# A change to a kernel

A Trainium2 kernel in raw Bass. Each change is traced through the code before it is run; then its result is given, and at the end why.

## The inputs

From the reference program:

~~~python
D_MODEL = 1024
BATCH = 1
SEQ = 256
DEPTH = 2
N_A_LAYERS = DEPTH // 2
N_B_LAYERS = DEPTH - N_A_LAYERS
M_HEADS = 4
M_DV = D_MODEL // M_HEADS
M_DK = M_DV // 2
M_CHUNK = 64
GATE_CAP = 15.0
M_QK_W = M_HEADS * M_DK
M_V_W = M_HEADS * M_DV
M_IN_COLS = 2 * M_QK_W + 2 * M_V_W + 2 * M_HEADS
M_SPLITS = [M_QK_W, 2 * M_QK_W, 2 * M_QK_W + M_V_W, 2 * M_QK_W + 2 * M_V_W, 2 * M_QK_W + 2 * M_V_W + M_HEADS]
A_HEAD_DIM = 64
A_Q_HEADS = D_MODEL // A_HEAD_DIM
A_KV_HEADS = 4
A_GROUP = A_Q_HEADS // A_KV_HEADS
WINDOW = 128
ROPE_DIM = A_HEAD_DIM // 4
ROPE_THETA = 500000.0
D_FF = 4 * D_MODEL
PLE_DIM = 256
LN_EPS = 1e-5
DEEPNORM_ALPHA = (2 * DEPTH) ** 0.25
DEEPNORM_BETA = (8 * DEPTH) ** -0.25
DEPTH_2 = 1
HEAD_DIM = 64
N_HEADS_NSA = 8
N_KV_NSA = 2
GROUP_NSA = N_HEADS_NSA // N_KV_NSA
N_HEADS_FOX = 8
MIX_WIDTH = (N_HEADS_NSA + N_HEADS_FOX) * HEAD_DIM
NSA_Q_W = N_HEADS_NSA * HEAD_DIM
NSA_KV_W = N_KV_NSA * HEAD_DIM
FOX_W = N_HEADS_FOX * HEAD_DIM
D_PLE = 256
def setup_inputs(seed=0):
    out = dict(first_inputs(seed))
    for name, value in second_inputs(seed + 1).items():
        if name != "x":
            out[name + "_2"] = value
    return out
def setup_inputs(seed=0):
    import zlib
    import numpy as np
    out = dict(_drawn_inputs(seed))
    spreads = {}
    factors = {'a_b_igate': 58.458,
     'a_head_norm_g': 8.0,
     'kv_b': 4.555,
     'b_b_q': 8.0,
     'b_sinks': 8.0,
     'ple_b_gate': 8.0,
     'ffn1_norm_2': 2.808,
     'q_norm_nsa_2': 4.938,
     'k_norm_cmp_2': 30.547,
     'k_norm_slc_2': 8.0,
     'k_norm_win_2': 8.0,
     'cmp_pos_k_2': 8.0,
     'cmp_pos_v_2': 25.809,
     'q_norm_fox_2': 4.44,
     'k_norm_fox_2': 3.766,
     'ffn2_norm_2': 4.224,
     'ple_gate_norm_2': 28.662,
     'ple_norm_2': 12.147,
     'out_norm_nsa_2': 3.624,
     'out_norm_fox_2': 3.8}
    for name, (base, spread) in spreads.items():
        noise = np.random.default_rng([zlib.crc32(name.encode()), seed]).standard_normal(out[name].shape)
        drawn = base * np.exp(spread * noise) if base else spread * noise
        out[name] = jnp.asarray(drawn.astype(out[name].dtype))
    for name, factor in factors.items():
        out[name] = (out[name] * factor).astype(out[name].dtype)
    return out
~~~

## The kernel

This version passes the check below. Parts that the changes do not touch are left out, as marked.

~~~python
import math
from contextlib import ExitStack
import numpy as np
import concourse.bass as bass
from concourse import mybir
F32 = mybir.dt.float32
F32R = mybir.dt.float32r
BF16 = mybir.dt.bfloat16
I32 = mybir.dt.int32
ALU = mybir.AluOpType
ACT = mybir.ActivationFunctionType
AX = mybir.AxisListType
P = 128
# ... lines 14 to 17 left out
BANK = 512
# ... lines 19 to 34 left out
N_CMP = (SEQ - CMP_BLOCK) // CMP_STRIDE + 1
# ... lines 36 to 39 left out
class Signal:
    def __init__(self, sem):
        self.sem, self.total = sem, 0
class Chain:
    def __init__(self, eng, steps):
        self.eng, self.steps = eng, steps
# ... lines 46 to 70 left out
def plan_weights(a):
# ... lines 72 to 75 left out
    def cols(w, n0, n1):
# ... lines 77 to 86 left out
    def mlp(up, down, hid, width):
# ... lines 88 to 90 left out
        def piece_down(c):
            cols(down[c * width:(c + 1) * width, :], 0, D)
# ... lines 93 to 99 left out
    def ple(gate, proj):
        cols(proj, 0, D)
        early.append(len(loads))
        for c in range(2):
            cols(gate, c * BANK, (c + 1) * BANK)
# ... lines 105 to 121 left out
    cols(a["b_w_q"][0], 512, 1024)
# ... lines 123 to 129 left out
    cols(a["w_in_2"][0], 512, 1024)
    cols(a["w_in_2"][0], 0, 512)
# ... lines 132 to 140 left out
    for n0 in (1816, 2328):
        cols(a["w_in_2"][0], n0, n0 + BANK)
# ... lines 143 to 147 left out
    slot_of, after, last, usual = [], [], None, []
# ... lines 149 to 161 left out
def parts_of(K, n):
    if K.slot_of[n] is None:
# ... lines 164 to 172 left out
    out, at = [], 0
# ... lines 174 to 197 left out
def split_high(K, act, n):
    if n < len(K.loads):
        act.wait_ge(K.slot_loaded[n % SLOTS], 16 * sum(len(K.loads[m]) for m in range(n % SLOTS, n + 1, SLOTS)))
        if K.part_after[n] is not None:
# ... lines 202 to 215 left out
def split_half_high(K, act, n, j):
    if n < len(K.loads) and half_of(load_size(K, n), j):
# ... lines 218 to 220 left out
        elif n == 0 or lo == 0:
            act.wait_ge(K.slot_loaded[n % SLOTS], 16 * sum(len(K.loads[m]) for m in range(n % SLOTS, n + 1, SLOTS)))
            if K.part_after[n] is not None:
# ... lines 224 to 235 left out
def weights_here(K, pe, n, half=1):
# ... lines 237 to 247 left out
    return K.nc.tensor.matmul(out, x[1], w[0], start=False, stop=stop)
# ... lines 249 to 275 left out
def up_rows(K, pe, c, q, first):
    nc = K.nc
    for half in range(2):
        w = [joined(x, KT // 2, BANK) for x in parts_of(K, first + half)]
        tiles = [(k, half * KT // 2 + k, j) for k in range(KT // 2) for j in range(2)]
        cols = lambda j: slice((2 * q + j) * P, (2 * q + j + 1) * P)
        for k, kk, j in tiles:
            if k % 2 == 0 and j == 0:
                weights_here(K, pe, first + half, k // 2)
            nc.tensor.matmul(K.psum[:, rows_bank(q, j), :].rearrange("p (a n) -> p a n", a=2), w[0][:, k, cols(j)],
                             K.xT_both[:, :, kk, :], start=kk == 0, stop=False)
        for k, kk, j in tiles:
            mm = nc.tensor.matmul(K.psum[:, rows_bank(q, j), 0:SEQ], w[1][:, k, cols(j)], K.xT[0][:, kk, :],
# ... lines 289 to 291 left out
        elif half == 1:
            mm.then_inc(K.filled.sem, 1)
def gated_bank(q, g):
    return 6 - 2 * q + g
def gated_rows(K, pe, q, first):
    nc = K.nc
    cols = slice(q * P, (q + 1) * P)
    for half in range(2):
# ... lines 300 to 302 left out
        for k, kk, g in tiles:
            nc.tensor.matmul(K.psum[:, gated_bank(q, g), :].rearrange("p (a n) -> p a n", a=2), w[0][:, k, g, cols],
                             K.xT_both[:, :, kk, :], start=kk == 0, stop=False)
        for k, kk, g in tiles:
            mm = nc.tensor.matmul(K.psum[:, gated_bank(q, g), 0:SEQ], w[1][:, k, g, cols], K.xT[0][:, kk, :],
# ... lines 308 to 310 left out
        elif half == 1:
            mm.then_inc(K.filled.sem, 1)
def feed_forward(K, count, width, gated, tail, embedding=False, rows={}):
# ... lines 314 to 321 left out
    fill0, act0, hid0 = K.filled.total, K.act_took.total, K.hidden_ready.total
# ... lines 323 to 338 left out
    K.filled.total += count
# ... lines 340 to 345 left out
    emb_load, emb_fill0, emb_took0 = K.next_load, K.filled.total, K.act_took.total
    if embedding:
        K.filled.total += 2 * TT - 1
# ... lines 349 to 371 left out
    def up_ready(eng, c, t):
        if t == 0:
            eng.wait_ge(K.filled.sem, fill0 + c + 1)
# ... lines 375 to 414 left out
    def _(pe):
        def up(c, t):
# ... lines 417 to 435 left out
            for half in range(2):
# ... lines 437 to 440 left out
                elif half == 1:
                    mm.then_inc(K.filled.sem, 1)
# ... lines 443 to 481 left out
        def embedding_piece(t, h):
# ... lines 483 to 491 left out
            mm.then_inc(K.load_used if i == 2 * TT - 1 else K.filled.sem, 1)
# ... lines 493 to 531 left out
    def _(act):
# ... lines 533 to 582 left out
        def own(step, *args):
            if step == "copy":
# ... lines 585 to 588 left out
                else:
                    act.wait_ge(K.filled.sem, emb_fill0 + i + 1)
# ... lines 591 to 594 left out
    def _(dve):
        for step, *args in steps():
            if step == "split":
                split_ahead(K, dve, "dve", *args)
            elif step == "hidden":
# ... lines 600 to 609 left out
                if gated and c >= 1:
                    both = hid[:, c % 2, t, 0:BANK]
                    if c >= 3:
                        dve.wait_ge(K.rows_high.sem, rhigh0 + TT * (c - 3) + t + 1)
                    nc.vector.tensor_tensor(both.rearrange("p (g n) -> p g n", g=2), gated_rows_halves(t)[0],
# ... lines 615 to 619 left out
                    nc.vector.tensor_tensor(both[:, 0:SEQ], both[:, 0:SEQ], row[:, :],
# ... lines 621 to 662 left out
class Tail:
    def __init__(self, K, kind, ready, order, gain=None, shift=None, step=None, column=None, lead=None, ready_x=False,
                 by_rstd=False):
        self.by_rstd = by_rstd
        self.ready_x, self.order = ready_x, order
        self.K, self.kind, self.ready, self.lead = K, kind, ready, lead
        self.gain, self.shift, self.step, self.column = gain, shift, step, column
        self.scaled = column is not None
        self.marks, self.row_loads = {}, list(K.row_loads)
        self.region, K.region = K.region, None
        self.stat0, self.rstd0 = K.stat_ready.total, K.rstd_ready.total
        self.rows0, self.square0 = K.rows_ready.total, K.square_ready.total
        self.turned0, self.high0, self.low0 = K.turned.total, K.high_turned.total, K.low_turned.total
        self.lead_load = K.next_load
        if kind == "layer":
            K.stat_ready.total += TT
            K.rows_ready.total += 2 * TT
        if kind == "root":
            K.rows_ready.total += 2 * TT if step is not None else 0
            K.square_ready.total += 2 * TT
        if kind != "plain":
            K.rstd_ready.total += TT
        K.turned.total += 2 * TT
        K.high_turned.total += 2 * TT
        K.low_turned.total += 2 * TT
        K.led = lead is not None
    def rows(self, eng, t, h):
        if self.kind == "layer" or self.step is not None:
# ... lines 691 to 699 left out
        K, nc = self.K, self.K.nc
# ... lines 701 to 766 left out
        K, nc = self.K, self.K.nc
# ... lines 768 to 788 left out
    def pe(self, pe, own=None):
        K, nc = self.K, self.K.nc
        for step, *args in self.order[0]():
# ... lines 792 to 801 left out
            elif step == "lead":
# ... lines 803 to 808 left out
                if half == 1:
                    mm.then_inc(K.filled.sem, 1)
# ... lines 811 to 813 left out
        K, nc = self.K, self.K.nc
# ... lines 815 to 833 left out
        at = first - h * KT // 2
        return self.K.psum[:, 4 + 2 * t + h, at * P:(at + n) * P].rearrange("p (k n) -> p k n", k=n)
    def scale(self, first):
        return self.K.cols[:, self.column + first:self.column + first + 1] if self.scaled else 1.0
# ... lines 838 to 1244 left out
def rotate_both(K, ch, x, table=1, done=None):
    nc = K.nc
    n = x.shape[2]
    at = table * TT * HALF
# ... lines 1249 to 1258 left out
    if done is None:
        ch.do(last)
    else:
        last.then_inc(done.sem, 1)
def taken_in(K, c, t):
    return {0: [(K.uqa[:, t, 512:640], 0, 128), (K.uqa[:, t, 768:896], 128, 256), (K.uqa[:, t, 640:768], 256, 384),
                (K.uv2[:, t, VSL:VWN], 384, 512)],
            1: [(K.uqa[:, t, 0:512], 0, 512)],
            2: [(K.uqa[:, t, 896:1024], 0, 128), (K.uv2[:, t, VWN:VF], 128, 280), (K.uv2[:, t, FL:VW], 280, 288)],
            3: [(K.uqf[:, t, 0:512], 0, 512)],
# ... lines 1269 to 1275 stand in the diff
        self.sc0, self.ms0, self.pr0 = K.scores_ready.total, K.masked_scores.total, K.probs_ready.total
        self.kp0, self.tu0 = K.probs_kept.total, K.probs_turned.total
# ... lines 1278 to 1284 stand in the diff
        K.mask_written.total += sum(self.filled)
        for signal in (K.scores_ready, K.masked_scores, K.probs_ready, K.probs_turned, K.values_ready):
            signal.total += self.n
        K.probs_kept.total += self.kept(self.n)
        K.act_turned.total += sum(by_act)
        K.dve_turned.total += self.n - sum(by_act)
        K.group_out.total += len(groups)
    def kept(self, i):
        return sum(1 for u in self.units[:i] if u["keep"] is not None)
    def tiles(self, u):
        return [(s, min(P, u["size"] - s)) for s in range(0, u["size"], P)]
    def copied(self, eng, i):
        if self.by_act[i]:
            eng.wait_ge(self.K.act_turned.sem, self.ac0 + sum(self.by_act[:i + 1]))
# ... lines 1299 to 1305 stand in the diff
        for pair in range(4):
            u = self.units[i + pair]
            nc.tensor.matmul(K.psum[:, self.banks[i], pair * n:(pair + 1) * n], u["q"], u["k"], start=pair == 0,
                             stop=False, skip_group_check=True)
        mask = self.units[i]["mask"][1].unsqueeze(1).broadcast_to([P, N_Q, N_CMP])
        nc.tensor.matmul(K.psum[:, self.banks[i], 0:4 * n], K.ident16[:, :], mask, start=False, stop=True,
                         skip_group_check=True).then_inc(K.scores_ready.sem, 4)
    def joint_maximum(self, dve, ch, i):
        K, nc, n = self.K, self.K.nc, 8 * N_CMP
        by_head = lambda x: x.rearrange("p (h n) -> p h n", n=N_CMP)
        dve.wait_ge(K.scores_ready.sem, self.sc0 + i + 4)
        scores, top = by_head(K.psum[:, self.banks[i], 0:n]), K.neg_max[:, 2 * i:2 * i + 8]
        ch.do(nc.vector.tensor_reduce(top, scores, AX.X, ALU.max, negate=True))
        dve.wait_ge(K.probs_turned.sem, self.tu0 + i)
        nc.vector.tensor_tensor(by_head(K.cmp_probs[:, :]), scores, top.unsqueeze(2).broadcast_to([P, 8, N_CMP]),
                                ALU.add).then_inc(K.masked_scores.sem, 4)
    def joint_keep(self, dve, ch, i):
        K, nc = self.K, self.K.nc
        probs = K.cmp_probs[:, :].rearrange("p (h n) -> p h n", n=N_CMP)
        dve.wait_ge(K.probs_ready.sem, self.pr0 + i + 4)
        ch.do(nc.vector.tensor_reduce(K.sums[:, 2 * i:2 * i + 8], probs, AX.X, ALU.add))
# ... lines 1327 to 1333 stand in the diff
        for n, u in enumerate(two):
            if self.filled[i + n]:
                pe.wait_ge(K.mask_written.sem, self.mw0 + sum(self.filled[:i + n + 1]))
            elif self.prior[i + n] is not None:
                pe.wait_ge(K.probs_ready.sem, self.pr0 + self.prior[i + n] + 1)
# ... lines 1339 to 1345 stand in the diff
        for n, u in enumerate(two):
            if self.filled[i + n]:
                continue
            out = self.pair(i + n)
            if u["size"] == P and u["fill"] is not None:
                whole = K.psum[:, self.banks[i + n], :].rearrange("p (a n) -> p a n", a=2)
                nc.tensor.matmul(whole[:, :, P:SEQ], K.ident16[:, :],
                                 K.window16[:, 0:P].unsqueeze(1).broadcast_to([P, 2, P]), start=False, stop=False,
                                 skip_group_check=True)
            if u["bias"] is not None:
# ... lines 1356 to 1359 left out
            nc.tensor.matmul(out[:, :, lo:lo + w], K.ident16[:, :], mask.unsqueeze(1).broadcast_to([P, 2, w]),
                             start=False, stop=True, skip_group_check=True).then_inc(K.scores_ready.sem, 1)
    def turn(self, pe, i):
        K, nc, u = self.K, self.K.nc, self.units[i]
        if u["joint"]:
            pe.wait_ge(K.probs_kept.sem, self.kp0 + self.kept(i) + 4)
            self.copied(pe, i - 1)
            nc.tensor.transpose(K.psum[0:8 * N_CMP, self.turn_bank, 0:P], K.cmp_probs[:, :],
# ... lines 1368 to 1370 left out
        if u["keep"] is not None:
# ... lines 1372 to 1374 left out
        for a in range(2):
            for j, (s, w) in enumerate(self.tiles(u)):
                tr = nc.tensor.transpose(K.psum[0:w, self.turn_bank, (2 * a + j) * P:(2 * a + j + 1) * P],
                                         self.probs[:, i % 3, a, s:s + w], K.ident[:, :])
        tr.then_inc(K.probs_turned.sem, 1)
    def values(self, pe, i):
        K, nc, u = self.K, self.K.nc, self.units[i]
        if u["joint"]:
            self.copied(pe, i + 3)
            pe.wait_ge(K.group_out.sem, self.og0 + i // 4)
            nc.tensor.matmul(K.psum[:, self.value_bank, :], self.probsT[i % self.depth][0:8 * N_CMP, 0:P],
# ... lines 1386 to 1391 left out
        for n in (i, i + 1):
            u = self.units[n]
            for a in range(2):
                at = u["cols"][a] % 8 * HD
                for j in range(len(tiles)):
                    for q in range(0, P, 32):
                        col = (2 * a + j) * P + q
                        mm = nc.tensor.matmul(K.psum[q:q + 32, self.value_bank, at:at + HD],
                                              self.probsT[n % self.depth][:, col:col + 32], u["v"][a][j], start=(j == 0),
                                              stop=(j == len(tiles) - 1))
        mm.then_inc(K.values_ready.sem, 2)
    def turned_values(self, pe, i, taken):
        K, nc, two = self.K, self.K.nc, self.units[i:i + 2]
# ... lines 1405 to 1407 left out
        tiles, t = self.tiles(two[0]), i // 2 % 2
        out = K.psum[:, self.value_bank, :].rearrange("p (a q) -> p a q", a=2)[:, :, t * P:(t + 1) * P]
        for j in range(len(tiles)):
            for n, u in enumerate(two):
                probs = self.probsT[(i + n) % self.depth].rearrange("p (a j q) -> p a j q", a=2, j=2)
                mm = nc.tensor.matmul(out[n * HD:(n + 1) * HD, :, :], u["v"][0][j], probs[:, :, j, :],
                                      start=t == 0, stop=j == len(tiles) - 1, skip_group_check=True)
        mm.then_inc(K.values_ready.sem, 2)
    def copy(self, eng, i):
        K, nc, u = self.K, self.K.nc, self.units[i]
# ... lines 1418 to 1420 left out
        if u["joint"]:
            nc.scalar.activation(self.probsT[i % self.depth][0:8 * N_CMP, 0:P], K.psum[0:8 * N_CMP, self.turn_bank, 0:P],
                                 ACT.Copy).then_inc(K.act_turned.sem, 4)
            return
        w = min(P, u["size"])
        if u["size"] > P:
            src, dst = K.psum[:, self.turn_bank, :], self.probsT[i % self.depth]
        else:
            src, dst = [z.rearrange("p (a j q) -> p a j q", a=2, j=2)[:, :, 0, :]
                        for z in (K.psum[0:w, self.turn_bank, :], self.probsT[i % self.depth][0:w, :])]
        if self.by_act[i]:
            nc.scalar.activation(dst, src, ACT.Copy).then_inc(K.act_turned.sem, 1)
        else:
            nc.vector.tensor_copy(dst, src).then_inc(K.dve_turned.sem, 1)
    def exponentials(self, act, i):
        K, nc, u = self.K, self.K.nc, self.units[i]
        if u["joint"]:
            act.wait_ge(K.masked_scores.sem, self.ms0 + i + 4)
            nc.scalar.activation(K.cmp_probs[:, :], K.cmp_probs[:, :], ACT.Exp).then_inc(K.probs_ready.sem, 4)
            return
        act.wait_ge(K.masked_scores.sem, self.ms0 + i + 1)
        if i >= 3:
            act.wait_ge(K.probs_turned.sem, self.tu0 + i - 2)
        for a in range(2):
            e = nc.scalar.activation(self.probs[:, i % 3, a, 0:u["size"]], self.pair(i)[:, a, :], ACT.Exp,
                                     bias=K.neg_max[:, u["cols"][a]:u["cols"][a] + 1],
                                     accum_out=K.sums[:, u["cols"][a]:u["cols"][a] + 1])
        e.then_inc(K.probs_ready.sem, 1)
    def fill(self, act, i):
        K, nc, u = self.K, self.K.nc, self.units[i]
        act.wait_ge(K.probs_ready.sem, self.pr0 + self.prior[i] + 1)
        nc.scalar.activation(self.pair(i), u["fill"].unsqueeze(1).broadcast_to([P, 2, u["size"]]),
                             ACT.Copy).then_inc(K.mask_written.sem, 1)
    def maximum(self, dve, ch, i):
        K, nc, u = self.K, self.K.nc, self.units[i]
        if u["joint"]:
            self.joint_maximum(dve, ch, i)
            return
        dve.wait_ge(K.scores_ready.sem, self.sc0 + i + 1)
        first, second = u["cols"]
        top = K.neg_max[:, first:second + 1:second - first]
        m = nc.vector.tensor_reduce(top, self.pair(i), AX.X, ALU.max, negate=True)
        if u["sink"] is not None:
            ch.do(m)
            h = u["sink"]
            m = nc.vector.tensor_tensor(top, top, K.neg_sinks[:, h:h + 3:2], ALU.min)
        m.then_inc(K.masked_scores.sem, 1)
    def sink_logit(self, dve, p):
        K, nc = self.K, self.K.nc
        dve.wait_ge(K.masked_scores.sem, self.ms0 + 2 * p + 2)
        g = p // 2
        nc.vector.tensor_tensor(K.sink_share[:, 4 * p:4 * p + 4], K.neg_max[:, 4 * p:4 * p + 4],
                                K.neg_sinks[:, 4 * g:4 * g + 4], ALU.subtract).then_inc(K.sink_logits.sem, 1)
    def sink_exponential(self, act, p):
        K, nc = self.K, self.K.nc
# ... lines 1476 to 1478 left out
    def scale(self, dve, ch, p):
        K, nc = self.K, self.K.nc
# ... lines 1481 to 1485 left out
        for i in (2 * p, 2 * p + 1):
            u = self.units[i]
            for a, col in enumerate(u["cols"]):
                probs = self.probs[:, i % 3, a, 0:u["size"]]
                m = nc.vector.tensor_scalar(probs, probs, K.sums[:, col:col + 1], None, ALU.mult)
            m.then_inc(K.probs_kept.sem, 1)
    def keep(self, dve, ch, i):
        if self.units[i]["joint"]:
            self.joint_keep(dve, ch, i)
    def shares_of(self, dve, ch, g):
        K, nc = self.K, self.K.nc
        dve.wait_ge(K.probs_ready.sem, self.pr0 + 4 * g + 4)
        if self.units[4 * g]["joint"]:
# ... lines 1499 to 1501 left out
        if self.groups[g]["gate"] is not None:
            ch.do(nc.vector.tensor_tensor(K.recip[:, :], K.recip[:, :], self.groups[g]["gate"], ALU.mult))
    def group(self, dve, ch, g):
        K, nc = self.K, self.K.nc
        dve.wait_ge(K.values_ready.sem, self.va0 + 4 * g + 4)
        out = K.psum[:, self.value_bank, :].rearrange("p (h d) -> p h d", d=HD)
        z = self.groups[g]["z"]
        r = K.recip[:, :].unsqueeze(2).broadcast_to([P, 8, HD])
        z = z.rearrange("p (h d) -> p h d", d=HD)
        if not self.groups[g]["add"]:
            nc.vector.tensor_tensor(z, out, r, ALU.mult).then_inc(K.group_out.sem, 1)
            dve.wait_ge(K.group_out.sem, self.og0 + g + 1)
        else:
# ... lines 1515 to 1518 left out
            dve.wait_ge(K.z_added.sem, self.za0 + sum(x["add"] for x in self.groups[:g + 1]))
class Input:
    def __init__(self, K, src, buf):
        self.K, self.src, self.buf = K, src, buf
        self.turned0, self.high0, self.low0 = K.input_turned.total, K.input_high.total, K.input_low.total
        for signal in (K.input_turned, K.input_high, K.input_low):
            signal.total += PLE // P
        K.p_loads += 1
        self.loads = K.p_loads
    def sp(self, sp):
        K = self.K
        sp.dma_start(self.buf[:, :, :], self.src.rearrange("(t p) d -> p t d", p=P)).then_inc(K.p_loaded, 16)
    def pe(self, pe):
        K, nc = self.K, self.K.nc
# ... lines 1533 to 1541 left out
        K, nc = self.K, self.K.nc
# ... lines 1543 to 1546 left out
        K, nc = self.K, self.K.nc
# ... lines 1548 to 1551 left out
class OutProduct:
    def __init__(self, K, first, stat=None):
        self.K, self.first, self.sums0 = K, first, K.sums_ready.total
        self.stat = stat or stationary(K.xT)
        K.sums_ready.total += 3
# ... lines 1557 to 1562 left out
        K, n = self.K, self.first + load
# ... lines 1564 to 1575 left out
        K, n = self.K, self.first + load
# ... lines 1577 to 1589 left out
        K, n = self.K, self.first + load
# ... lines 1591 to 1602 left out
def sink_mixer(K, a, tail):
# ... lines 1604 to 1606 left out
    led, K.led = K.led, False
# ... lines 1608 to 1613 left out
    filled0, took0 = K.filled.total, K.dve_took.total
    K.filled.total += 3
# ... lines 1616 to 1623 left out
    units = []
    for g in range(4):
        for t in range(TT):
            for half in range(2):
                size = (t + 1) * P
                rows = slice(half * HD, (half + 1) * HD)
                units.append(dict(q=[K.attT1[rows, pair, t * P:(t + 1) * P] for pair in (2 * g, 2 * g + 1)],
                                  k=[K.keys1[rows, g, 0:size]] * 2, size=size, bias=None,
                                  keep=True, sink=4 * g + half, joint=False,
                                  cols=[8 * g + 4 * t + half + 2 * a for a in range(2)],
# ... lines 1634 to 1636 left out
    at = Units(K, units, [], K.probs1, K.probsT1, banks=[4 + i % 2 for i in range(16)], turn_bank=6, value_bank=7, by_act=[True] * 16)
    out = OutProduct(K, first + OUT, lambda kk, t: [x[:, kk, t * P:(t + 1) * P] for x in K.zT8])
    given = Input(K, a["p"][1, 0], K.p1)
    K.region = K.values_ready.sem, at.va0 + len(units)
# ... lines 1641 to 1875 left out
    def _(pe):
        for step, *args in pe_steps():
            if step == "dense":
# ... lines 1879 to 1906 left out
                elif k == 3 and half == 1:
                    mm.then_inc(K.filled.sem, 1)
# ... lines 1909 to 1989 left out
    def _(dve):
        ch = Chain(dve, K.dve_step)
        for step, *args in dve_steps():
            if step == "low":
                split_half_low(K, dve, first + args[0], args[1])
            elif step == "take":
# ... lines 1996 to 2000 left out
                if t == 0:
                    dve.wait_ge(K.filled.sem, filled0 + c + 1)
# ... lines 2003 to 2051 left out
def nsa_mixer(K, a, tail):
# ... lines 2053 to 2055 left out
    led, K.led = K.led, False
# ... lines 2057 to 2064 left out
    filled0, act0, dve0 = K.filled.total, K.act_took.total, K.dve_took.total
# ... lines 2066 to 2078 left out
    K.filled.total += 6
# ... lines 2080 to 2109 left out
    units, groups = [], []
    kinds = [("slc", 0), ("win", 0), ("slc", 1), ("cmp", 0), ("win", 1), ("cmp", 1), ("fox", 0), ("fox", 1)]
    for kind, t in kinds:
        q0, q1 = t * P, (t + 1) * P
        size = (t + 1) * P
        values = lambda at: [K.uv2[:, s, at:at + HD] for s in range(t + 1)]
        for n in range(4):
            kv, half = n // 2, n % 2
            pairs, rows = (2 * kv, 2 * kv + 1), slice(half * HD, (half + 1) * HD)
            two = [2 * pair + half for pair in pairs]
            u = dict(q=[K.attT2[rows, (12 if kind == "fox" else 0) + pair, q0:q1] for pair in pairs], size=size,
                     mask=(t * P, K.window16[:, P:SEQ]), bias=None, keep=None, sink=None, fill=None, joint=False,
                     cols=[2 * len(units) // 8 * 8 + h for h in two])
            if kind == "fox":
                u.update(k=[K.keysF[rows, pair, 0:size] for pair in pairs],
                         bias=[(K.sel16[:, h, :], K.fox16[:, 0:size]) for h in two],
                         v=[values(VF + h * HD) for h in two])
            elif kind == "cmp":
                u.update(q=K.attT2[:, n, q0:q1], k=K.cmp_kT[:, n // 2, :, :], size=N_CMP, keep=K.cmp_keep[:, t, :],
                         mask=(0, K.cmp_mask16[:, t, :]), joint=n == 0)
            else:
                first_key, vc = (0, VSL) if kind == "slc" else (2, VWN)
                u.update(k=[K.keys2[rows, first_key + kv, 0:size]] * 2, v=[values(vc + kv * HD)] * 2)
            units.append(u)
        z = K.z[:, t, 512:1024] if kind == "fox" else K.z[:, t, 0:512]
        gate = None
        if kind != "fox":
            which = ("cmp", "slc", "win").index(kind)
            gate = K.uv2[:, t, GA:VF].rearrange("p (h c) -> p h c", c=3)[:, :, which]
# ... lines 2139 to 2145 stand in the diff
    follow = tail(out.ready)
    heads = lambda c, h, part: (K.uqa if part < 3 else K.uqf)[:, :, c:c + h * HD].rearrange("p t (h d) -> p t h d",
                                                                                           d=HD)
    TILE_BANK = [2, 3, 6, 7, 1, 0, 1, 0]
    TILE_PART = [3, 3, 2, 4, 5, 5, 6, 6]
    TILE_ORDER = [2, 0, 1, 3, 4, 5, 6, 7]
    tile_index = TILE_ORDER.index
    z_col = K.col_of["out_nsa"]
    gains = lambda i, h: K.head_gain[:, i, :].unsqueeze(1).unsqueeze(1).broadcast_to([P, TT, h, HD])
# ... lines 2155 to 2157 left out
    def pe_steps():
# ... lines 2159 to 2170 left out
        yield "dense", 2, 0, 0, range(4)
        yield "tiles", 2
        yield "dense", 2, 1, 0, range(4)
        yield "tiles", 0
        yield "tiles", 1
        yield "cw1", 1, 0, range(4)
        yield "cw1", 1, 0, range(4, 8)
        yield "scores", 0
        yield "dense", 3, 0, 1, range(2)
# ... lines 2180 to 2186 stand in the diff
        yield "tiles", 3
        yield "turn", 2
        yield "fl",
        yield "cw1", 1, 1, range(4, 8)
        yield "scores", 4
        yield "turn", 3
        yield "dense", 3, 1, 0, range(2)
        yield "dense", 3, 1, 1, range(2)
        yield "dense", 3, 1, 1, range(2, 4)
        yield "turn", 4
# ... lines 2197 to 2203 stand in the diff
        yield "hidturn", 1
        yield "scores", 8
        yield "turn", 7
        yield "dense", 4, 0, 0, range(2)
        yield "dense", 4, 0, 1, range(2)
        yield "turn", 8
        yield "values", 4
        yield "values", 6
        yield "scores", 10
# ... lines 2213 to 2244 left out
        yield "tiles", 4
        yield "tiles", 5
        yield "values", 16
        yield "values", 18
        yield "turn", 20
        yield "tiles", 6
        yield "tiles", 7
        yield "values", 20
        yield "scores", 24
# ... lines 2254 to 2260 stand in the diff
        yield "values", 24
        yield "scores", 28
        yield "turn", 27
        yield "out", 1, 0, 1
        yield "zturn", 1, 0
        yield "values", 26
        yield "turn", 28
        yield "scores", 30
        yield "turn", 29
# ... lines 2270 to 2398 left out
    def dve_steps():
# ... lines 2400 to 2414 left out
        yield "mean", 1
        yield "take", 2, 1
        yield "rotate", 1
        yield "norm", 1
        yield "low", 9, 0
        yield "scores", 0
        yield "gain", 2
        yield "mean", 2
        yield "scores", 1
        yield "sigmoid",
        yield "low", 9, 1
        yield "rotate", 2
        yield "scores", 2
        yield "norm", 2
        yield "scores", 3
        yield "low", 11, 0
        yield "shares", 0
        yield "gate", 0
        yield "low", 11, 1
        yield "low", 12, 1
        yield "scores", 4
        yield "low", 13, 0
        yield "scores", 5
        yield "gate", 2
        yield "group", 0
        yield "scores", 6
        yield "scores", 7
        yield "take", 3, 1
        yield "shares", 1
        yield "hidT", 0
        yield "scores", 8
        yield "scores", 9
        yield "low", 13, 1
        yield "low", 14, 0
        yield "hidT", 1
        yield "scores", 10
        yield "scores", 11
        yield "group", 1
        yield "low", 14, 1
# ... lines 2454 to 2481 left out
        yield "scores", 20
        yield "low", 17, 0
        yield "keep", 20
        yield "zturn", 0, 0
        yield "group", 4
        yield "shares", 5
        yield "low", 17, 1
        yield "scores", 24
        yield "scores", 25
        yield "group", 5
        yield "low", 18, 0
        yield "root", 1, 0
        yield "scores", 26
        yield "scores", 27
        yield "shares", 6
        yield "low", 18, 1
        yield "root2", 1, 0
        yield "scores", 28
        yield "scores", 29
        yield "low", 19, 0
        yield "group", 6
        yield "zturn", 1, 0
        yield "scores", 30
        yield "scores", 31
        yield "low", 19, 1
        yield "shares", 7
# ... lines 2508 to 2536 left out
    def _(pe):
        for step, *args in pe_steps():
            if step == "dense":
# ... lines 2540 to 2570 left out
                elif k == 3 and half == 1:
                    mm.then_inc(K.filled.sem, 1)
# ... lines 2573 to 2725 left out
    def _(act):
        for step, *args in act_steps():
            if step == "high":
                split_half_high(K, act, first + args[0], args[1])
            elif step == "take" and args[1] == 0:
                c, _ = args
                act.wait_ge(K.filled.sem, filled0 + c + 1)
# ... lines 2733 to 2805 left out
            elif step == "zturn":
# ... lines 2807 to 2810 left out
                for k in range(4):
                    kk = 4 * part + k
                    m = nc.scalar.activation(K.xT[0][:, kk, t * P:(t + 1) * P], K.psum[:, bank, k * P:(k + 1) * P],
                                             ACT.Copy, scale=K.cols[:, z_col + kk:z_col + kk + 1])
# ... lines 2815 to 2817 left out
    def _(dve):
        ch = Chain(dve, K.dve_step)
        for step, *args in dve_steps():
# ... lines 2821 to 2839 left out
            elif step == "mean":
# ... lines 2841 to 2844 left out
                ch.do(nc.vector.tensor_reduce(K.head_ms[:, :, 0, f:f + h],
                                              K.squares2[:, :, 0:h * HD].rearrange("p t (h d) -> p t h d", d=HD),
                                              AX.X, ALU.add))
# ... lines 2848 to 2872 left out
            elif step == "blocks":
# ... lines 2874 to 2876 left out
                for h in range(N_KV):
                    tok = K.kc2[:, which, h, :].rearrange("p (n s) -> p s n", s=CMP_STRIDE)
                    for half in range(2):
                        js = slice(half * JJ // 2, (half + 1) * JJ // 2)
                        m = nc.vector.tensor_tensor(
                            K.block_sum2[:, which, js, h * N_CMP:(h + 1) * N_CMP],
                            tok[:, 0:CMP_STRIDE:2, half:half + N_CMP],
                            K.cols[:, pos + half * JJ // 2:pos + (half + 1) * JJ // 2].unsqueeze(2).broadcast_to(
                                [P, JJ // 2, N_CMP]), ALU.add)
                m.then_inc(K.blocks_added.sem, 1)
            elif step == "picks":
                nc.vector.memset(K.block_sum2[:, :, :, nb:32], 0.0)
                nc.vector.tensor_reduce(K.cmp_heads[:, :], K.ident[:, 0:8 * N_CMP].rearrange(
                    "p (h n) -> p h n", n=N_CMP), AX.X, ALU.add)
                nc.vector.tensor_reduce(K.picks[:, :], K.ident[:, :].rearrange("p (c n) -> p n c", c=4), AX.X,
# ... lines 2892 to 2911 left out
            elif step == "ck":
# ... lines 2913 to 2921 left out
                ch.do(nc.vector.tensor_reduce(K.cmp_ms[:, 0:N_KV], K.cmp_sq2[:, :, :], AX.X, ALU.add))
# ... lines 2923 to 2982 left out
            elif step == "zturn":
# ... lines 2984 to 2986 left out
                for k in range(4):
                    kk = 4 * part + k
                    dst = [x[:, kk, t * P:(t + 1) * P] for x in K.xT]
                    m = nc.vector.scalar_tensor_tensor(dst[1], K.psum[:, bank, k * P:(k + 1) * P],
                                                       K.cols[:, z_col + kk:z_col + kk + 1], dst[0].bitcast(F32),
# ... lines 2992 to 3027 left out
def mlstm_mixer(K, a, tail):
# ... lines 3029 to 3039 left out
    K.col_of, n = {}, 0
    for name, vec in lists:
        K.col_of[name] = n
        n += vec.shape[0] // P
    K.n_cols = n
    K.small_loads = len(lists) + 9
# ... lines 3046 to 3051 left out
    K.region = K.values_ready.sem, H
    follow = tail(out.ready)
    bank = lambda c, t: 2 * ((c + 1) % 2) + t
# ... lines 3055 to 3057 left out
        return sum(len(mlstm_gated(K, b, s)) for b in range(c + 1) for s in range(TT) if (b, s) <= (c, t))
# ... lines 3059 to 3256 left out
    def _(sp):
# ... lines 3258 to 3280 left out
        sp.wait_ge(K.scores_ready.sem, H)
# ... lines 3282 to 3285 left out
    def _(pe):
# ... lines 3287 to 3289 left out
        for step, *args in pe_steps():
            if step == "dense":
# ... lines 3292 to 3301 left out
                if c == 0 and t == 0:
# ... lines 3303 to 3314 left out
                    if half == 1:
                        mm.then_inc(K.filled.sem, 1)
                    continue
                for k in ks:
# ... lines 3319 to 3321 left out
                    if c == 1:
                        for j in range(2):
                            cols = slice((2 * t + j) * P, (2 * t + j + 1) * P)
                            mm = product(K, K.psum[:, bank(c, t), j * SEQ:(j + 1) * SEQ],
                                         [w[0][:, k, cols], w[1][:, k, cols]], [x[:, kk, :] for x in K.xT],
# ... lines 3327 to 3332 left out
                elif k == 3 and half == 1:
                    mm.then_inc(K.filled.sem, 1)
# ... lines 3335 to 3381 left out
            elif step == "scores":
# ... lines 3383 to 3403 left out
                mm.then_inc(K.scores_ready.sem, 1)
# ... lines 3405 to 3455 left out
    def _(act):
# ... lines 3457 to 3459 left out
        for step, *args in act_steps():
# ... lines 3461 to 3468 left out
            elif step == "take":
                c, t = args
                if t == 0 and c < 7:
                    act.wait_ge(K.filled.sem, c + 1)
# ... lines 3473 to 3486 left out
            elif step == "colturn":
                act.wait_ge(K.cols_turned.sem, 1)
                nc.scalar.activation(K.cols[:, 0:K.n_cols], K.psum[:, 5, 0:K.n_cols],
# ... lines 3490 to 3510 left out
            elif step == "scores":
                h, = args
                act.wait_ge(K.scores_ready.sem, h + 1)
# ... lines 3514 to 3524 left out
            elif step == "zturn":
# ... lines 3526 to 3529 left out
                for k in range(4):
                    kk = 4 * part + k
                    m = nc.scalar.activation((K.zT, K.xT)[part][0][:, kk, t * P:(t + 1) * P],
                                             K.psum[:, Z_BANK[part][t], k * P:(k + 1) * P], ACT.Copy,
                                             scale=K.cols[:, z_col + kk:z_col + kk + 1])
# ... lines 3535 to 3539 left out
    def _(dve):
        ch = Chain(dve, K.dve_step)
        S, G = K.mstat, K.gates
# ... lines 3543 to 3554 left out
        for step, *args in dve_steps():
# ... lines 3556 to 3647 left out
            elif step == "zturn":
                t, part = args
                dve.wait_ge(K.z_high.sem, 2 * part + t + 1)
                for k in range(4):
                    kk = 4 * part + k
                    dst = [x[:, kk, t * P:(t + 1) * P] for x in (K.zT, K.xT)[part]]
                    m = nc.vector.scalar_tensor_tensor(dst[1], K.psum[:, Z_BANK[part][t], k * P:(k + 1) * P],
                                                       K.cols[:, z_col + kk:z_col + kk + 1], dst[0].bitcast(F32),
# ... lines 3656 to 3693 left out
    K.scores_ready.total += H
# ... lines 3695 to 3698 left out
    K.filled.total += IN
# ... lines 3700 to 3751 left out
def embed(K, tail, gate_bias=None, gain=None, rows={}, parts=()):
# ... lines 3753 to 3761 left out
    fill0, logit0, gate0, x0 = K.filled.total, K.logits_ready.total, K.gate_ready.total, K.updated.total
    sq0, st0, rs0 = K.square_ready.total, K.stat_ready.total, K.rstd_ready.total
    K.filled.total += 2 if tail else 3
    K.logits_ready.total += n if gate_bias is not None else 0
    K.gate_ready.total += n if tail else n + 1
    K.updated.total += n if tail else n + 1
    if gain is not None:
# ... lines 3769 to 3774 left out
    def columns(h, c):
        lo, hi = (0, BANK) if c is None else (c * BANK // 2, (c + 1) * BANK // 2)
        return slice(h * BANK + lo, h * BANK + hi)
    def gate_product(eng, h, t, c=None):
        if t == 0:
            eng.wait_ge(K.filled.sem, fill0 + h + 1)
        elif c == 0:
            eng.wait_ge(K.filled.sem, fill0 + 3)
# ... lines 3783 to 3795 left out
    def _(pe):
        def gate_piece(h, half, t, i, c=None):
            cols = slice(0, BANK) if c is None else slice(c * BANK // 2, (c + 1) * BANK // 2)
# ... lines 3799 to 3801 left out
            for k in (2 * i, 2 * i + 1):
                kk = half * KT // 2 + k
                mm = product(K, K.psum[:, 4 if c == 1 else 2 * t + h, cols], stationary(K.xT)(kk, t),
                             [x[:, k, cols] for x in w], kk == 0, kk == KT - 1)
            if i == 1 and c == 0:
                if half == 1:
                    mm.then_inc(K.filled.sem, 1)
            elif i == 1 and t == 1:
                mm.then_inc(K.load_used, 1)
            elif i == 1 and half == 1:
                mm.then_inc(K.filled.sem, 1)
# ... lines 3813 to 3835 left out
    def _(act):
        if gain is not None:
# ... lines 3838 to 3842 left out
        def sigmoid(h, t, c=None):
            s = columns(h, c)
            if gate_bias is None:
# ... lines 3846 to 3851 left out
            nc.scalar.activation(K.z[:, t, s], src, ACT.Sigmoid,
                                 scale=K.rstd[:, t:t + 1] if gate_bias is None else 1.0).then_inc(
# ... lines 3854 to 3869 left out
    def _(dve):
        ch = Chain(dve, K.dve_step)
        if gain is not None:
# ... lines 3873 to 3889 left out
        if gain is not None:
# ... lines 3891 to 3895 left out
        for t in range(TT if gate_bias is not None else 0):
# ... lines 3897 to 3908 left out
        else:
            for t in range(TT if gate_bias is not None else 0):
# ... lines 3911 to 3915 left out
    def _(pool):
        if gain is not None:
# ... lines 3918 to 3925 left out
def build(nc, a, out):
    K = Kit()
    K.nc = nc
    with ExitStack() as ctx:
# ... lines 3930 to 3933 left out
        K.ring = sb("ring", [P, SLOTS, SLOT])
        K.w_both = sb("w_both", [P, 2, PARTS, SLOT], F32R)
        K.wh, K.wl = [K.w_both[:, i, :, :] for i in range(2)]
        K.x = sb("x", [P, TT, D])
        K.xT_both = sb("xT", [P, 2, KT, SEQ], F32R)
        K.xT = [K.xT_both[:, i, :, :] for i in range(2)]
        shared = (nc.sbuf_base + 31) // 32 * 32
        K.spare = sb("spare", [P, 2 * HIDT])
        K.hidT = [nc.alloc_sbuf_tensor_at(name, [P, 2, 4, SEQ], F32R, offset=shared + 4 * i * HIDT)
                  for i, name in enumerate(("hidT_high", "hidT_low"))]
        K.z = sb("z", [P, TT, D])
        K.rows = sb("rows", [P, ROWS, D])
        K.psum = ctx.enter_context(nc.psum_tensor("psum", [P, NBANK, BANK], F32))
        K.ident = sb("ident", [P, P])
        K.sel = K.spare[:, 4 * SEQ:4 * SEQ + FOX * P].rearrange("p (f n) -> p f n", f=FOX)
        K.sel16 = sb("sel16", [P, FOX, P], BF16)
        K.fox16 = sb("fox16", [P, SEQ], BF16)
        K.fox_mid = sb("fox_mid", [FOX, SEQ], BF16)
        K.fox_rest = sb("fox_rest", [FOX, SEQ])
        K.ones = sb("ones", [P, SEQ])
        K.minus_half = sb("minus_half", [P, 32])
        K.causal = sb("causal", [P, SEQ])
        K.window = sb("window", [P, SEQ])
        K.cmp_mask = sb("cmp_mask", [P, TT, N_CMP])
        K.cmp_keep = sb("cmp_keep", [P, TT, N_CMP])
        K.inv_freq = sb("inv_freq", [P, HALF])
        K.cols = sb("cols", [P, 80])
        K.positions = sb("positions", [P, TT], I32)
        K.index = sb("index", [P, TT], I32)
        K.pos_f = sb("pos_f", [P, 2 * TT])
        K.angle = sb("angle", [P, 5, 2 * TT * HALF])
        K.cos_sin = sb("cos_sin", [P, 2, 2 * TT * HALF])
        K.rot = sb("rot", [P, 4, A_Q_HEADS, HALF])
        K.gate_bias = sb("gate_bias", [P, 3])
        K.sinks = sb("sinks", [P, A_Q_HEADS])
        K.head_gain = sb("head_gain", [P, 6, HD])
        K.stat = sb("stat", [P, TT, 6])
        K.rstd = sb("rstd", [P, TT])
        K.half_rstd = sb("half_rstd", [P, TT])
        K.bn = sb("bn", [P, TT, 2, 6])
        K.bn8 = sb("bn8", [P, TT * M_HEADS, 6])
        K.mean_var = sb("mean_var", [P, TT * M_HEADS, 2])
        K.mstat = sb("mstat", [P, 5, TT * M_HEADS])
        K.u_col = sb("u_col", [P, TT * M_HEADS])
        K.exp_m = sb("exp_m", [P, TT * M_HEADS])
        K.neg_max = sb("neg_max", [P, 64])
        K.sums = sb("sums", [P, 64])
        K.recip = sb("recip", [P, 8])
        K.head_ms = sb("head_ms", [P, TT, 3, 28])
        arena_at = (nc.sbuf_base + 31) // 32 * 32
        arena = sb("arena", [P, ARENA])
        K.early_high, K.early_low = [nc.alloc_sbuf_tensor_at(name, [P, SLOT], F32R, offset=arena_at + 4 * (EARLY + i * SLOT))
                                     for i, name in enumerate(("early_high", "early_low"))]
# ... lines 3987 to 3993 left out
        K.hid = cut(0, P, 2, TT, 512)
        K.hid_flat = cut(0, P, TT, D)
        K.rel = cut(2048, P, TT, 512)
        K.scratch = cut(3072, P, TT, D)
        K.e = K.scratch
        K.p = cut(5120, P, TT, PLE)
        flat = [h[:, :, :, :].rearrange("p b j n -> p (b j n)") for h in K.hidT]
        K.pT = [sb("pT_high", [P, PLE // P, SEQ], F32R), sb("pT_low", [P, PLE // P, SEQ], F32R)]
        K.qk = cut(0, P, TT, D)
        K.h_raw = cut(0, P, TT, M_HEADS, M_DV + 1)
        K.o = cut(2056, P, TT, D + 8)
        K.qkT = cut(4120, P, 2 * M_HEADS, SEQ)
        K.v_ext = cut(6168, P, TT, M_HEADS, M_DV + 1)
        K.decayed = cut(8224, P, 2, 3 * P)
        z_flat = K.z[:, :, :].rearrange("p t d -> p (t d)")
        K.zT = [h[:, 0, :, :] for h in K.hidT]
        K.decay = z_flat[:, 6 * P:12 * P].rearrange("p (b n) -> p b n", b=2)
        K.gates = K.rows[0:FOX, 2:4, :].rearrange("p r n -> p (r n)").rearrange("p (g n) -> p g n", g=8)
        SK = SEQ + 8
        QA_W = (A_Q_HEADS + A_KV_HEADS) * HD
        K.uqa = cut(0, P, TT, 1024)
        K.uqf = cut(2048, P, TT, 1024)
        K.uv2 = cut(4096, P, TT, VW)
        K.attT2 = cut(5696, P, 16, SEQ)
        K.keys2 = cut(5696 + 4 * SEQ, P, 4, SEQ)
        K.keysF = K.spare[:, 0:4 * SEQ].rearrange("p (j n) -> p j n", j=4)
        K.probsT2 = [cut(at, P, 512) for at in (0, 512, 7744, 8256)]
        K.group_tmp2 = cut(1024, P, 512)
        K.squares2 = K.z[:, :, 512:1024]
# ... lines 4023 to 4063 left out
        K.filled = Signal(sem("filled"))
# ... lines 4065 to 4093 left out
        K.scores_ready = Signal(sem("scores_ready"))
# ... lines 4095 to 4134 left out
        K.masked_scores = Signal(sem("masked_scores"))
# ... lines 4136 to 4229 left out
~~~

## The check

Each version is built for the chip and then run in the instruction-level simulator with its race detector on. The run must end, and the outputs must be finite and agree with the reference within bounds. A version can fail by a data race, a semaphore race, a deadlock, NaN or inf, wrong values, a read of memory that it has not written, or a refusal by the build. The simulator fills memory that was never written with NaN and refuses most reads of bytes that still belong to an earlier tile. The race detector takes semaphore waits and drains, with what follows from them, as order. Queue order serves between TensorE's matmuls and transposes, except in the row-tile case below; on another engine it does not order a compute instruction's write after an earlier compute instruction's read, whatever the distance. It also counts as data races, when nothing orders them, two engines on one PSUM bank and 32-partition quadrant, reads included; two matmuls from different row tiles of one tiling mode into one bank and quadrant; and two Pool instructions in which different Q7 cores both read or both write the same 16 partitions, the cores being counted from each operand's start partition. A wait on an engine's compute instruction covers its earlier compute instructions. Most reads of SBUF or PSUM bytes last written under another tensor's name are refused, padding included.

## Change 1, to the kernel above

~~~diff
--- before.py
+++ after.py
@@ -1269,7 +1269,7 @@
             4: [(K.uqf[:, t, 512:1024], 0, 512)],
             5: [(K.uv2[:, t, VF:FL], 0, 512)]}[c]
 class Units:
-    def __init__(self, K, units, groups, probs, probsT, banks, turn_bank, value_bank, by_act):
+    def __init__(self, K, units, groups, probs, probsT, banks, turn_bank, value_bank, by_act, fours=()):
         self.K, self.units, self.groups, self.n = K, units, groups, len(units)
         self.probs, self.probsT, self.depth = probs, probsT, len(probsT)
         self.banks, self.turn_bank, self.value_bank, self.by_act = banks, turn_bank, value_bank, by_act
@@ -1278,7 +1278,9 @@
         self.ac0, self.vc0 = K.act_turned.total, K.dve_turned.total
         self.va0, self.og0, self.za0 = K.values_ready.total, K.group_out.total, K.z_added.total
         K.z_added.total += sum(x["add"] for x in groups)
-        same = lambda i: [j for j in range(i) if banks[j] == banks[i]]
+        self.fours = fours
+        first_of = lambda i: next((f for f in fours if f <= i < f + 4), i)
+        same = lambda i: [j for j in range(first_of(i)) if banks[j] == banks[i]]
         self.prior = [same(i)[-1] if same(i) else None for i in range(self.n)]
         self.filled = [u["fill"] is not None and p is not None for u, p in zip(units, self.prior)]
         self.mw0 = K.mask_written.total
@@ -1299,7 +1301,9 @@
         else:
             eng.wait_ge(self.K.dve_turned.sem, self.vc0 + i + 1 - sum(self.by_act[:i + 1]))
     def pair(self, i):
-        return self.K.psum[:, self.banks[i], :].rearrange("p (a n) -> p a n", a=2)[:, :, 0:self.units[i]["size"]]
+        at = P if any(f + 2 <= i < f + 4 for f in self.fours) else 0
+        both = self.K.psum[:, self.banks[i], :].rearrange("p (a n) -> p a n", a=2)
+        return both[:, :, at:at + self.units[i]["size"]]
     def joint_scores(self, pe, i):
         K, nc, n = self.K, self.K.nc, 2 * N_CMP
         pe.wait_ge(K.probs_ready.sem, self.pr0 + self.prior[i] + 1)
@@ -1327,7 +1331,7 @@
         nc.vector.tensor_tensor(probs, probs, self.units[i]["keep"].unsqueeze(1).broadcast_to([P, 8, N_CMP]),
                                 ALU.mult).then_inc(K.probs_kept.sem, 4)
     def scores(self, pe, i):
-        K, nc, two = self.K, self.K.nc, self.units[i:i + 2]
+        K, nc, two = self.K, self.K.nc, self.units[i:i + (4 if i in self.fours else 2)]
         if two[0]["joint"]:
             self.joint_scores(pe, i)
             return
@@ -1339,7 +1343,7 @@
         for a in range(2):
             for n, u in enumerate(two):
                 mm = nc.tensor.matmul(self.pair(i + n)[:, a, :], u["q"][a], u["k"][a],
-                                      start=a == 0 and not self.filled[i + n],
+                                      start=a == 0 and n < 2 and not self.filled[i + n],
                                       stop=a == 1 and self.filled[i + n], skip_group_check=True)
                 if a == 1 and self.filled[i + n]:
                     mm.then_inc(K.scores_ready.sem, 1)
@@ -2139,7 +2143,7 @@
         groups.append(dict(z=z, gate=gate, add=kind in ("win", "cmp")))
     at = Units(K, units, groups, K.probs2, K.probsT2,
                banks=[(2 if i < 24 else 4) + i % 2 for i in range(32)], turn_bank=6,
-               value_bank=7, by_act=[True] * 32)
+               value_bank=7, by_act=[True] * 32, fours=(0, 4, 24))
     out = OutProduct(K, first + OUT)
     given = Input(K, a["p_2"][0, 0], K.p2)
     K.region = K.values_ready.sem, at.va0 + len(units)
@@ -2180,7 +2184,6 @@
         yield "dense", 3, 0, 0, range(2)
         yield "cw1", 1, 1, range(4)
         yield "turn", 0
-        yield "scores", 2
         yield "turn", 1
         yield "dense", 3, 0, 1, range(2, 4)
         yield "dense", 3, 0, 0, range(2, 4)
@@ -2197,7 +2200,6 @@
         yield "hidturn", 0
         yield "values", 0
         yield "values", 2
-        yield "scores", 6
         yield "turn", 5
         yield "dense", 3, 1, 0, range(2, 4)
         yield "turn", 6
@@ -2254,7 +2256,6 @@
         yield "out", 0, 0, 0
         yield "out", 0, 0, 1
         yield "turn", 24
-        yield "scores", 26
         yield "turn", 25
         yield "out", 1, 0, 0
         yield "turn", 26
~~~

### Trace

1. The hunks in order.
 - `Units.__init__` gains `fours=()`.
 - `first_of` and `same` change `prior`, the unit whose exponentials must precede a bank's reuse.
 - `pair(i)` gets a column offset of 128 inside each 256-column half for units f+2 and f+3.
 - `scores` covers four units when `i in self.fours`.
 - `start` is limited to `n < 2`.
 - `nsa_mixer` passes `fours=(0, 4, 24)`.
 - The steps `"scores", 2`, `"scores", 6` and `"scores", 26` leave `pe_steps`.
 - Touched: PSUM banks 2 and 3 (units below 24), banks 4 and 5 (units 24 to 31), `scores_ready`, and the waits on `probs_ready`.

2. Which units are grouped? `kinds` gives four units each: slc0 is 0-3, win0 is 4-7, slc1 is 8-11, cmp0 is 12-15, win1 is 16-19, cmp1 is 20-23, fox0 is 24-27, fox1 is 28-31. The starts 0, 4 and 24 all have t=0, so `size` is 128. Offset 128 plus 128 is 256, which just fills the half. Units 0 and 2 take bank 2 at columns 0-127, 256-383 and 128-255, 384-511. Units 1 and 3 take bank 3 in the same way. No bytes overlap.

3. Do the accumulation flags survive the sharing? For a=0 the order is n=0 (start, bank 2), n=1 (start, bank 3), n=2 (no start, bank 2), n=3 (no start, bank 3). The Trainium skill's PSUM page says a first matmul clears the written bits of the whole bank on its quadrants, and that later matmuls without the flag overwrite where bits are clear. Units 2 and 3 therefore overwrite stale data, and so does a=1 for every unit. The masks then add onto set bits. Disjoint columns are used, which is the allowed idiom. The values are right.

4. Do different row tiles meet in one bank? `rows = slice(half * HD, (half + 1) * HD)` with `half = n % 2`, and the bank is also chosen by `i % 2`. Bank 2 gets only rows 0-63 and bank 3 only rows 64-127 among the K=64 products. The identity mask uses all 128 rows, another tiling mode. This closes on `banks=[(2 if i < 24 else 4) + i % 2 ...]`.

5. The values of `prior`. Units 0-3: None. Unit 4: `same` over range(4) gives 0 and 2, so 2; unit 5: 3; unit 6: `first_of` is 4, so 2; unit 7: 3. Unit 8: 6. Unit 9: 7. Unit 12, joint: 10. Units 24-27: None. Units 28 and 29: 26 and 27; 30 and 31: 28 and 29. `scores` 4 waits for `pr0 + 3` and `pr0 + 4`, covering all of units 0-3. Reuse between groups of four is protected. The sink mixer passes no `fours`, so its `first_of(i)` is i and its `prior` is as before.

6. Counts: `fill` is None in this mixer, so `filled` is False and each unit increments `scores_ready` once on its mask matmul. Four units give four increments, and `signal.total += self.n` with n=32 still matches. Could the removal deadlock? `scores` 0 now needs no probabilities, and `scores` 4 needs exponentials of units 2 and 3, whose maxima need only `sc0 + 3` and `sc0 + 4`, both supplied by `scores` 0. `turn` 0 and `turn` 1 come after. No cycle shows in the printed lines.

7. What went with the removed `"scores", 2`? Formerly `prior[2]` was 0, so the PE waited for `probs_ready` at `pr0 + 1` before writing bank 2 for unit 2. Both the vector read and the scalar read of unit 0 had ended by then. Now the mask loop runs in this order:
 - unit 0 mask, bank 2, `scores_ready` = sc0+1
 - unit 1 mask, bank 3, sc0+2
 - unit 2 mask, bank 2, sc0+3
 - unit 3 mask, bank 3, sc0+4

8. What does the vector side wait for? `maximum` has `dve.wait_ge(K.scores_ready.sem, self.sc0 + i + 1)`. For i=0 it passes at sc0+1. It then runs `tensor_reduce(top, self.pair(i), ...)` on bank 2, all 128 partitions. The PE's unit 2 mask matmul writes `out[:, :, lo:lo + w]` in bank 2, all 128 partitions, and has no wait between itself and the unit 0 increment. The increment at sc0+1 covers the PE's instructions up to unit 0's mask only. Does disjointness of columns help? No: the PSUM page guards by bank and quadrant, and different addresses in one bank still collide. The check counts it too.

9. Could another wait on the vector queue order it? Before `"scores", 0` come `norm` 1 and `"low", 9, 0`; their waits are not all printed. For unit 4 the step before is `"low", 12, 1`, and for unit 24 it is `"low", 17, 1`. To close the question, each would have to depend on a PE instruction after the whole group of four masks. In `maximum` itself nothing does. The same shape repeats for unit 1 against unit 3 in bank 3, and for 4 against 6, 5 against 7, 24 against 26, 25 against 27.

10. A second pairing, reads against reads. `exponentials(0)` waits for `ms0 + 1` and reads `self.pair(0)` in bank 2. `maximum(2)` waits for `sc0 + 3` and reads bank 2. Formerly sc0+3 implied probs_ready at pr0+1. That link is gone. Steps `"mean", 2` and `"low", 9, 1` lie between and may wait on ScalarE through lines left out, so this instance alone is not certain.

11. The clearer instance is units 5 and 7. The vector queue runs `scores` 5, `gate` 2, `group` 0, `scores` 6, `scores` 7. `group` 0 waits for `va0 + 4`, which `values` 2 supplies. On the PE `values` 2 comes after `turn` 4 but before `turn` 5, so it shows `exponentials(4)` done and says nothing of `exponentials(5)`. `maximum(7)` then reads bank 3 on `sc0 + 8`, already delivered by `scores` 4, while `exponentials(5)` may still read bank 3. Only `gate` 2, whose body is left out, could order that pair.

12. Other places. `turn` and `values` use banks 6 and 7, and `turn` the unchanged `probs` slots `i % 3`; `exponentials(3)` still waits for `probs_turned`. These close on `if i >= 3: act.wait_ge(K.probs_turned.sem, ...)`. The sliced `pair` remains a legal three-level PSUM pattern in one bank. No SBUF grows.

13. Weighing. Arithmetic, flags, counts and group-to-group reuse hold. The first fault to be met is the vector maximum of unit 0 on bank 2 beside the PE's mask matmul of unit 2 on the same bank and quadrants, since the release at `sc0 + 1` precedes that matmul. The ScalarE and VectorE reads of one bank (5 against 7, and others) rank second. The forecast is a PSUM bank data race.

Verdict before the run: it fails with a data race (chance of passing: 5 in 100).

### Result

The version failed with a data race.

~~~text
PsumBankConflict: PSUM bank conflict (core 0): DVE READ(psum) and the earlier PE WRITE(psum) both use PSUM bank 2, partitions 0-31, and nothing orders them: the earlier instruction is PE instruction #4239 and engine DVE is only synchronized with PE instructions through #4237.
Prior Instruction I-5693 :  PE Matmult out=[dt.float32@psum_set+1152:[[4096, 128], [256, 2], [1, 128]]] in=[dt.bfloat16@window16_set+128:[[256, 128], [0, 2], [1, 128]], dt.bfloat16@ident16_set:[[128, 128], [1, 128]]] start_tensor_calc=False stop_tensor_calc=True tile_size=(128, 128) tile_position=(0, 0)  update:S[scores_ready]++1
Current Instruction I-11465 : DVE TensorReduce wait:S[scores_ready]>=21 out=[dt.float32@neg_max_set:[[64, 128], [2, 2]]] in=[dt.float32@psum_set+1024:[[4096, 128], [256, 2], [1, 128]]] op=AluOpType.max axis=AxisListType.X negate=True  update:S[masked_scores]++1
~~~

## Trying a fix

Steps 7 and 8 found this fault. PE #4239 is unit 2's mask in bank 2, at 1152 = 1024 + 128; DVE's maximum of unit 0 waits for 21 = sc0 + 1 and is synchronized only through #4237. This repair gives both orders: each bank's group writes before its maxima, and, for steps 10 and 11, `exponentials(i - 2)` before `maximum(i)`.

~~~diff
--- before.py
+++ after.py
@@ -1461,5 +1461,8 @@
             self.joint_maximum(dve, ch, i)
             return
-        dve.wait_ge(K.scores_ready.sem, self.sc0 + i + 1)
+        place = next((i - f for f in self.fours if f <= i < f + 4), None)
+        dve.wait_ge(K.scores_ready.sem, self.sc0 + i + (3 if place in (0, 1) else 1))
+        if place in (2, 3):
+            dve.wait_ge(K.probs_ready.sem, self.pr0 + i - 1)
         first, second = u["cols"]
         top = K.neg_max[:, first:second + 1:second - first]
~~~

Units f and f+1 now wait for the last mask in their bank, at sc0 + f + 3 and sc0 + f + 4. Units f+2 and f+3 wait for the exponentials two units earlier, which the removed PE steps used to require, so no new cycle is expected. No count or space total changes. The remaining risk is an order that left-out lines drew from the removed `scores` steps. A pass is more likely than not. Chance of passing: 77 in 100.

The patched version passed the check.

The run confirms that the patched version passes as a whole; it was not run on a chip. The patch cures the fault and keeps the groups of four. It gives up the overlap of a VectorE maximum with the later mask in its bank, and with the ScalarE exponentials two units earlier. The second wait rests on steps 10 and 11 and was not tested alone, so its need is not proven.

## Why change 1 failed

The deciding rule is that two engines conflict by PSUM bank and quadrant, even at disjoint columns. It is in the check's text and on the Trainium skill's PSUM page. Before change 1, the wait on `probs_ready` in the separate step `"scores", 2` protected the vector read. That page measured a TensorE write against a VectorE read raising `PSUM_COLLISION` with wrong reads, so the results on a chip can be wrong when the two overlap.

The trace in hindsight. The forecast was right, and steps 7 and 8 decided it. Step 6 is loose in one place: the joint units 12-15 and 20-23 do not each increment `scores_ready` on a mask matmul; `joint_scores` adds 4 once for four units, and the total of 32 holds. Step 9 left open whether lines left out order the pair; for unit 0 the message closes that. Step 9 also asks too much when it wants a dependence on a PE instruction after the whole group of four masks: for unit f the mask of unit f+2, the last one in its bank, is enough, and that is what the patch waits for. The repeats at units 1, 4, 5, 24 and 25 were not run past this stop. Steps 10 and 11 name a possible second fault, ScalarE and VectorE reading one bank; the failing run does not show it, and step 11 rests on left-out bodies of `turn` and `gate`. Its "Only `gate` 2" says more than the printed lines show: `values` 2 uses the ScalarE copies of units 2 and 3, and the ScalarE order is left out, so a wait on them could also cover `exponentials(5)`. The patched version cannot have that fault in these pairs, because `maximum` of the last two units of each group now waits for the exponentials two units earlier.

To carry over. When several units' matmuls are batched into one step that shares PSUM banks, check that every access by another engine is ordered, before or after, against each write of the batch into its bank and quadrant. A wait for a unit's own count orders only the writes up to that unit's mask; a later write into the bank needs a wait of its own, on one side or the other. Also check that a removed step did not carry the wait that kept two engines apart on that bank.
